# A change to a kernel

A Trainium2 kernel in raw Bass. Each change is traced through the code before it is run; then its result is given, and at the end why.

## The inputs

From the reference program:

~~~python
D_MODEL = 2048
BATCH = 1
SEQ = 256
DEPTH = 1
SSM_WIDTH = D_MODEL // 2
SSM_GROUP = 16
SSM_GROUPS = SSM_WIDTH // SSM_GROUP
SSM_STATE = 64
DT_MIN = 0.001
DT_MAX = 0.1
ATTN_HEADS = 8
HEAD_DIM = 128
ATTN_WIDTH = ATTN_HEADS * HEAD_DIM
MOBA_BLOCK = 256
MOBA_TOPK = 3
Q_BLOCK = 128
REL_BUCKETS = 32
REL_MAX_DIST = 128
D_FF = 4 * D_MODEL
N_MOD = 6
EPS = 1e-6
NEG_INF = -1e30
IN_WIDTH = SSM_WIDTH + 3 * ATTN_WIDTH + 2 * D_MODEL
D_RNN = 2048
N_RNN_BLOCKS = 8
RNN_BLOCK = D_RNN // N_RNN_BLOCKS
CONV_WIDTH = 4
LRU_C = 8.0
N_Q_HEADS = 32
N_KV_HEADS = 4
HEAD_DIM_2 = 64
Q_GROUP = N_Q_HEADS // N_KV_HEADS
WINDOW = 128
ATTN_BLOCK = 128
ROPE_THETA = 10000.0
D_FF_2 = 4 * D_MODEL
RMS_EPS = 1e-6
NEG_INF_2 = -1e30
IN_SPLITS = (D_RNN, D_RNN, N_Q_HEADS * HEAD_DIM_2, N_KV_HEADS * HEAD_DIM_2, N_KV_HEADS * HEAD_DIM_2, D_MODEL, D_MODEL)
IN_OFFSETS = tuple(int(o) for o in np.cumsum(IN_SPLITS)[:-1])
D_IN = int(sum(IN_SPLITS))
_drawn_inputs = setup_inputs
def setup_inputs(seed=0):
    out = dict(first_inputs(seed))
    for name, value in second_inputs(seed + 1).items():
        if name != "x":
            out[name + "_2"] = value
    return out
def setup_inputs(seed=0):
    import zlib
    import numpy as np
    out = dict(_drawn_inputs(seed))
    spreads = {}
    factors = {'rel_bias': 2.681,
     'norm_mix_g': 8.0,
     'ssm_a_re': 64.0,
     'ssm_a_im': 64.0,
     'ssm_log_dt': 64.0,
     'ssm_b_re': 64.0,
     'ssm_b_im': 64.0,
     'ssm_c_re': 64.0,
     'ssm_c_im': 64.0,
     'b_glu': 35.349,
     'norm_mlp_g': 5.078,
     'b_rg_a_2': 61.472,
     'b_rg_x_2': 8.0,
     'attn_sinks_2': 4.004,
     'conv_b_2': 3.519}
    for name, (base, spread) in spreads.items():
        noise = np.random.default_rng([zlib.crc32(name.encode()), seed]).standard_normal(out[name].shape)
        drawn = base * np.exp(spread * noise) if base else spread * noise
        out[name] = __import__('jax').numpy.asarray(drawn.astype(out[name].dtype))
    for name, factor in factors.items():
        out[name] = (out[name] * factor).astype(out[name].dtype)
    return out
~~~

## The kernel

This version passes the check below. Parts that the changes do not touch are left out, as marked.

~~~python
from contextlib import ExitStack
import math
import numpy as np
import concourse.bass as bass
from concourse import mybir
from concourse.alu_op_type import AluOpType as ALU
F32 = mybir.dt.float32
F32R = mybir.dt.float32r
I32 = mybir.dt.int32
ACT = mybir.ActivationFunctionType
AX = mybir.AxisListType.X
P = 128
# ... lines 13 to 17 left out
LOOK = 3
# ... lines 19 to 117 left out
def program(nc, ctx, I, out, scr_x, scr_b):
# ... lines 119 to 306 left out
        panel("w_out", i, w2("w_out"), 0, 16, i * 512, mg, lambda k: (mg_ready, k // 4 + 1), (evac_v["res1"], i + 1))
    def ffn(W1, W2, src, ready, hidden, c0, name2, freed2):
        for ch in range(4):
            for i in range(4):
                j = c0 + 4 * ch + i
                panel("ff1", j, W1, 0, 16, ch * 2048 + i * 512, src, ready, (evac_v["hid"], j + 1))
            for i in range(4):
                panel(name2, 4 * ch + i, W2, ch * 16, 16, i * 512, hidden,
                      lambda k, j=c0 + 4 * ch: (hid_ready, j + k // 4 + 1), freed2(4 * ch + i), True)
    ffn(w2("w_ff1"), w2("w_ff2"), h2, lambda k: (h2_ready, k + 1), hid, 0, "ff2",
        lambda i: (evac_v["ff"], i + 1))
    for i in range(4):
        panel("conv", i, w_in2, 0, 16, i * 512, H if i > 1 else HU,
              (lambda k: (H_ready, k + 1)) if i > 1 else (lambda k: (hu_ready, k + 1)), (evac_v["conv"], i + 1))
    by_H = lambda k: (H_ready, k + 1)
    def roped_panel(i):
        if i:
            panel("Q", i - 1, w_in2, 0, 16, 3584 + i * 512, H, by_H, (q_v, 2 * i + 1), True)
        else:
            panel("KV", 0, w_in2, 0, 16, 6144, H, by_H, (q_v, 1), True)
    for i in range(4):
        rg_panel("rg_a", i, I["w_rg_a_2"], (ra_a, 3 * i + 1))
        roped_panel(i)
        rg_panel("rg_x", i, I["w_rg_x_2"], (rx_a, i + 1))
        panel("yr", i, w_in2, 0, 16, 2048 + i * 512, H, by_H, (yr_a, 3 * i + 1))
    roped_panel(4)
    for i in range(4):
        panel("gr", i, w_in2, 0, 16, 6656 + i * 512, H, by_H, (evac_a["gr"], i + 1), True)
    for i in range(4):
        panel("rp", i, w2("w_rnn_proj_2"), 0, 16, i * 512, xc, lambda k: (yr_ready, k // 4 + 1), (evac_v["rp"], i + 1), True)
    for i in range(4):
        panel("gt", i, w_in2, 0, 16, 8704 + i * 512, H, by_H, (evac_a["gt"], i + 1), True)
    for i in range(4):
        panel("ap", i, w2("w_attn_proj_2"), 0, 16, i * 512, YA, lambda k: (YA_ready, k // 4 + 1), (evac_v["ap"], i + 1), True)
    for i in range(4):
        panel("wo2", i, w2("w_out_2"), 0, 16, i * 512, MG, lambda k: (mg_ready, 4 + k // 4 + 1), (evac_a["wo"], i + 1), True)
    ffn(w2("w_mlp_up_2"), w2("w_mlp_down_2"), H2, lambda k: (H2_ready, k + 1), HID, 16, "o", lambda i: (evac_v["o"], i + 1))
    assert len(unit_src) == NW
    for i in (0,):
        first, second = (x for x in panels if x.name == "ff1" and x.i in (i, i + 1))
        o = first.ids[0]
        turns = [o + t for t in (0, 8, 1, 9, 2, 10, 3, 11, 4, 5, 6, 7, 12, 13, 14, 15)]
        unit_src[o:o + 16], panel_of[o:o + 16] = [unit_src[n] for n in turns], [panel_of[n] for n in turns]
        for x in (first, second):
            x.ids = [n for n in range(o, o + 16) if panel_of[n] is x]
    end_of = {(x.name, x.i): x.last for x in panels}
    ends = {x.last: x for x in panels}
    place = {id(x): n for n, x in enumerate(panels)}
    order = {id(x): n for n, x in enumerate(x for x in panels if x.name not in ("KV", "Q"))}
    for x in panels:
        if x.two_sums:
            x.bank = 4 * (x.i % 2)
        elif x.name in ("o", "conv") or x.name == "ff2" and x.i < 12:
            x.bank = 2 * (x.i % 4)
        elif x.name in ("KV", "Q"):
            x.bank = 4
        elif x.name == "ff2":
            x.bank = 2 * (x.i % 2)
        else:
            x.bank = 2 * (order[id(x)] % 2)
    def passed(name, i):
        return unit_done, end_of[name, i] + 1
    wada = w2("w_ada")
    units = []
    acc_groups = [(2, 0), (2, 1), (3, 0), (3, 1), (4, 0), (4, 1), (5, 0), (5, 1)]
    def ada_src(g, q, kt):
        return wada[kt * P:(kt + 1) * P, g * D + q * 1024:g * D + q * 1024 + 1024].rearrange("p (k n) -> p k n", k=1)
    def weight_unit(n):
        return "w", n, 4 if panel_of[n].nk == 4 else 2, unit_src[n]
    for a in range(NADA):
        units.append(("row", a, 1, ada_src(a % 2, a // 32, a % 32 // 2)))
        units += [weight_unit(n) for n in EARLY.get(a, ())]
    NSTART = len(units)
    extra = [("acc", 16 * n + kt, 1, ada_src(g, q, kt)) for n, (g, q) in enumerate(acc_groups) for kt in range(16)]
    def close_at(n):
        while True:
            x = panel_of[n]
            if x.units < 8 or x.name in ("glu", "ps", "pa"):
                return n, 7
            if 2 <= x.ids.index(n) < 5 and (x.name != "ff1" or x.i > 1):
                return n, panels[place[id(x)] + 1].bank
            n += 1
    xs_, ys_ = zip(*ADAP)
    resume, closes = 0, []
    for n in range(NEARLY, NW):
        units.append(weight_unit(n))
        late = int(np.interp(n, xs_, ys_)) - 128 + len(extra)
        for e in range(min(1 if late < 4 else 2, late) if n >= resume else 0):
# ... lines 395 to 401 stand in the diff
    at_ada = [j for j, u in enumerate(units[:NSTART]) if u[0] != "w"]
    TICKS = []
    for a in range(NADA):
        TICKS += [a - NADA] + ([TAKEN[a]] if a in TAKEN else [])
    TICKS += range(len(TAKEN), NW)
    def prepared(n):
        if n < 0:
            return [at_ada[n + NADA]] + [at_unit[i] for i in EARLY.get(n + NADA, ())]
        if n < len(TAKEN):
            return []
        first = max(NSTART, at_unit[min(n - 1 + LOOK, NW - 1)] + 1)
# ... lines 413 to 418 stand in the diff
    rstd1 = PS[:, 4, T:2 * T]
    def norm_tile(k):
        return PS[:, ((2, 3, 5) if k < 8 else (5, 6, 7))[k % 8 % 3], 0:T]
    pair = lambda i, a, b: {i: fv(a, 1024), i + 1: fv(b, 1024)}
    tables, outputs = pair(RAWN, E0, E0 + 1024), pair(RAWN + 2, CT, CT + 1024)
    more = ((0, NXN, tables, None), (NXN, NWIDE, {**tables, **outputs}, (x_copied, 8)), (NWIDE, NSTART, outputs, (x_copied, 8)),
            (at_unit[97], at_unit[440], pair(RAWN, V, V + 1024), (y_done, 16)))
    def time_of(j):
        return next((t for t in more if t[0] <= j < t[1]), None)
    place_of, latest = [], [-1] * STAGES
    for j in range(len(units)):
        t = time_of(j)
        i = min([*range(RAWN), *(t[2] if t else ())], key=lambda i: latest[i])
        place_of.append(i)
        latest[i] = j
    def slot(j):
        return place_of[j]
    users = [[j for j in range(len(units)) if slot(j) == i] for i in range(STAGES)]
    nth = {j: n for u in users for n, j in enumerate(u)}
    def words(j):
        i = slot(j)
        return raw[:, i, :] if i < RAWN else time_of(j)[2][i]
    def before(j):
        return users[slot(j)][nth[j] - 1] if nth[j] else None
    def consumed(j):
        kind, n = units[j][0], units[j][1]
        return {"w": lo_done, "acc": acc_done, "row": row_done}[kind], n + 1
    def landed(j):
        return raw_in[slot(j)], 16 * (nth[j] + 1)
    def modacc_at(g, q):
        return modacc, acc_groups.index((g, q)) + 1
    def sync_program():
        for j, (kind, n, nk, src) in enumerate(units):
            if before(j) is not None:
                sp.wait_ge(*consumed(before(j)))
            if slot(j) >= RAWN and time_of(j)[3] and (before(j) is None or time_of(j) is not time_of(before(j))):
                sp.wait_ge(*time_of(j)[3])
            sp.dma_start(words(j).rearrange("p (k n) -> p k n", k=nk), src).then_inc(raw_in[slot(j)], 16)
        for q in range(4):
            for i in range(2):
                sp.wait_ge(f_out, 2 * q + i + 1)
                sp.dma_start(out[0, i * P:(i + 1) * P, q * 512:q * 512 + 512], Xt[:, i, q * 512:q * 512 + 512]).then_inc(out_saved, 16)
        sp.wait_ge(out_saved, 128)
        sp.wait_ge(x_saved, 16)
        sp.wait_ge(bias_saved, 16)
    X_TURN, COLUMNS, STD1, FACTOR1 = -NADA + 6, -NADA + 10, -NADA + 13, -NADA + 28
    B_TURN, MATRICES_C = -NADA + 11, len(TAKEN) + 2
    MATRIX = (-NADA + 17, -NADA + 18, -NADA + 19, -NADA + 37)
    MATRIX_TURN = (-NADA + 23, -NADA + 26, -NADA + 30, -NADA + 40)
    ROW_CLOSE, NORM1 = [-33, len(TAKEN)], [-32, len(TAKEN) + 1]
    def tensor_program():
        free = {b: (h_ready, 8) if b in (2, 3) else None for b in range(8)}
        def wait_bank(b):
            if free[b] is not None:
                pe.wait_ge(*free[b])
        def condition():
            pe.wait_ge(c_in, 32)
            pe.transpose(PS[:, 6, 0:16], S0[0:16, :], ident[0:16, 0:16]).then_inc(p_once.sem, 1)
        def columns():
            pe.wait_ge(small_in, 16 * 18)
            pe.wait_ge(*v_once.at("ldt"))
            for i, (S, n) in enumerate(((S0, 128), (S1, 128), (S2, 112), (S3, 96))):
                t = pe.transpose(PS[:, 7, i * 128:i * 128 + n], S[0:n, :], ident[0:n, 0:n])
            t.then_inc(p_once.sem, 1)
        def bias():
            pe.wait_ge(hot_in, 64)
            pe.wait_ge(*a_once.at("cols"))
            pe.matmul(PS[0:8, 7, 0:384], relb[0:32, :], hot[0:32, :], start=True, stop=True).then_inc(p_once.sem, 1)
            free[7] = v_once.at("row0")
        def x_turn():
            pe.wait_ge(x_in, 32)
            pe.wait_ge(*v_once.at("cact"))
            for f2 in range(8):
                bank = 4 + f2 % 3
                if f2 >= 3:
                    pe.wait_ge(x_copied, f2 - 2)
                for i in range(2):
                    for j in range(2):
                        kt = 2 * f2 + j
                        t = pe.transpose(PS[:, bank, j * T + i * P:j * T + i * P + P], xn[:, i, kt * P:(kt + 1) * P], ident[:, :])
# ... lines 499 to 502 left out
        def stats(point, src, made, read, bank=4):
# ... lines 504 to 875 left out
        def side(n):
# ... lines 877 to 895 left out
            for g, t in enumerate(close_tick):
                if n == t:
                    new.append((acc_fold if g else acc_close)(g, close_bank[g]))
# ... lines 899 to 935 left out
    def vector_program():
# ... lines 937 to 1089 left out
            for s in range(2):
                hs = slice(64 * s, 64 * s + 64)
                t = v.tensor_tensor(xh[hs, :, s, :], m_[hs, 0], m_[hs, 1], op)
            t.then_inc(b_made, 1)
        def matrices_c():
            spread = F[:, CT:CT + 2048].rearrange("p (c f s n) -> p c f s n", c=2, f=8, s=2)
            v.wait_ge(row_done, 64)
            v.wait_ge(bc_in, 64)
            v.wait_ge(hot_in, 64)
            for ci in range(2):
                for s in range(2):
                    t = v.tensor_scalar(spread[:, ci, :, s, :], csr[:, ci, :].rearrange("p (f n) -> p f n", f=8),
                                        part[:, 1 + s:2 + s], 1.0 if ci == 0 else -1.0, ALU.mult, ALU.mult)
                t.then_inc(c_masked, 1)
                yield
            for i in range(4):
                yield
            bc = lambda x: x.unsqueeze(2).broadcast_to([P, 32, 32])
            by_t = lambda x: x.rearrange("p (t m) -> p t m", t=32)
            c0, c1 = (by_t(fv(CT + 1024 * ci, 1024)) for ci in range(2))
            n0, n1 = (by_t(x) for x in ct2_)
            t0, t1 = by_t(xh_[0]), by_t(xh_[1])
            v.wait_ge(m_copied, 12)
            v.wait_ge(m_turned, 13)
            v.tensor_tensor(t0, c1, bc(ai), ALU.mult)
            v.tensor_tensor(n0, c0, bc(ar), ALU.mult).then_inc(v_own, 1)
            made = vt.one()
            yield
            v.wait_ge(v_own, made)
            v.tensor_tensor(n0, n0, t0, ALU.add)
            yield
            v.tensor_tensor(t1, c0, bc(ai), ALU.mult)
            v.tensor_tensor(n1, c1, bc(ar), ALU.mult).then_inc(v_own, 1)
            made = vt.one()
            yield
            v.wait_ge(v_own, made)
            v.tensor_tensor(n1, n1, t1, ALU.subtract).then_inc(v_once.sem, 1)
        def norm1(q):
            s8 = slice(8 * q, 8 * q + 8)
            tile = norm_tile
            v.wait_ge(modrow, q + 1)
            if q == 0:
                v.wait_ge(m_copied, 6)
            v.scalar_tensor_tensor(A1[:, s8], mod[:, 16 + 8 * q:24 + 8 * q], 1.0, cols[:, C_G1 + 8 * q:C_G1 + 8 * q + 8],
                                   ALU.add, ALU.mult).then_inc(v_own, 1)
            v.wait_ge(v_own, vt.one())
            v.wait_ge(*p_once.at("stat1"))
            v.wait_ge(*a_once.at("b"))
            for n in range(10):
                if n > 1:
                    k = 8 * q + n - 2
                    v.wait_ge(n1_hi, k + 1)
                    v.scalar_tensor_tensor(h.lo(k), tile(k), mod[:, k:k + 1], h.hi(k).bitcast(F32),
                                           ALU.add, ALU.subtract).then_inc(h_ready, 1)
                if n < 8:
                    k = 8 * q + n
                    if n > 2:
                        v.wait_ge(h_ready, k - 2)
                    v.scalar_tensor_tensor(tile(k), X3[:, k, :], A1[:, k:k + 1], rstd1, ALU.mult, ALU.mult).then_inc(n1_scaled, 1)
                if n == 9:
                    yield
        def factor1():
            v.wait_ge(*a_once.at("std1"))
            v.reciprocal(rt1, sd1).then_inc(v_own, 1)
            v.wait_ge(v_own, vt.one())
            for i in range(2):
                t = v.tensor_scalar(diag1[:, i * P:i * P + P], ident[:, :], rt1[:, i:i + 1], None, ALU.mult)
            t.then_inc(v_once.sem, 1)
        def rows_added(q):
            yield
            v.wait_ge(row_turned, q + 1)
            for g in range(2):
                o = 16 * g + 8 * q
                by_part = lambda a: a.rearrange("p (r c) -> p r c", r=4)
                sums = PS[:, row_close_bank[q], 8 * g:8 * g + 8].rearrange("p (c r) -> p r c", c=2)
                t = v.tensor_tensor(by_part(mod[:, o:o + 8]), sums, by_part(cols[:, C_BADA + o:C_BADA + o + 8]), ALU.add)
            t.then_inc(modrow, 1)
        def modulation(g):
            o = acc_groups[g][0] * 16 + acc_groups[g][1] * 8
            yield
# ... lines 1170 to 1177 stand in the diff
            v.wait_ge(v_own, vt.one())
# ... lines 1179 to 1184 stand in the diff
            v.wait_ge(acc_turned, g + 1)
            for q in range(4):
                rows_, sums = slice(32 * q, 32 * q + 32), PS[32 * q:32 * q + 32, bank, 0:32].rearrange("p (k b) -> p b k", b=4)
                t = v.tensor_tensor(mod[rows_, o:o + 8], sums[:, q, :], cols[rows_, C_BADA + o:C_BADA + o + 8], ALU.add)
            t.then_inc(modacc, 1)
        def ssm():
            for i in range(16):
                ft, j0 = i // 2, i % 2 * 2
                Ec, Es = etable(ft)
                cc, sn = Ec[:, j0:j0 + 2, :], Es[:, j0:j0 + 2, :]
                z, bu = zz_[i % 2], pairs_bu
                yield from ssm_pause(4 * i)
                if j0 == 0:
                    v.wait_ge(*e_at(ft))
                v.wait_ge(bu_done, i + 1)
                if i > 1:
                    v.wait_ge(z_used, i - 1)
                v.tensor_tensor(z[:, :, 0, :], bu[:, :, 1, :], sn, ALU.mult)
                v.tensor_tensor(z[:, :, 1, :], bu[:, :, 0, :], sn, ALU.mult).then_inc(rot_done, 1)
                v.wait_ge(rot_done, 2 * i + 1)
                v.tensor_tensor(bu, bu, cc.unsqueeze(2).broadcast_to([P, 2, 2, HALF]), ALU.mult).then_inc(rot_done, 1)
                yield from ssm_pause(4 * i + 1)
                v.wait_ge(rot_done, 2 * i + 2)
                v.tensor_tensor(bu[:, :, 0, :], bu[:, :, 0, :], z[:, :, 0, :], ALU.add).then_inc(v_own, 1)
                first = vt.one()
                v.tensor_tensor(bu[:, :, 1, :], bu[:, :, 1, :], z[:, :, 1, :], ALU.subtract).then_inc(v_own, 1)
                second = vt.one()
                for c in range(2):
                    v.wait_ge(v_own, (first, second)[c])
                    for e in range(2):
                        k = 2 * i + e
                        t = v.tensor_tensor_scan(z[:, e, c, :], mag2[:, k:k + 1].broadcast_to([P, HALF]), bu[:, e, c, :], 0.0, ALU.mult, ALU.add)
                t.then_inc(scan_done, 1)
                for p in (2, 3):
                    yield from ssm_pause(4 * i + p)
        def gelu(ft):
            yb = 6 + ft % 2
            x, g = ss[:, :], PS[:, yb, T:2 * T]
            v.wait_ge(y_done, 2 * ft + 2)
            if ft:
                v.wait_ge(yg_ready, ft)
            in_turn = lambda a: a.rearrange("p (c e) -> p c e", e=2)
            v.scalar_tensor_tensor(in_turn(x), in_turn(u3[:, ft, :]), cols[:, C_SD + ft:C_SD + ft + 1],
                                   PS[:, yb, 0:T].rearrange("p (e c) -> p c e", e=2), ALU.mult, ALU.add).then_inc(gelu_v, 1)
            yield
            yield
            v.wait_ge(gelu_a, 3 * ft + 1)
            v.scalar_tensor_tensor(g, g, 1.0, x, ALU.add, ALU.mult).then_inc(gelu_v, 1)
            yield
            yield
            v.wait_ge(gelu_a, 3 * ft + 2)
            v.scalar_tensor_tensor(g, g, 1.0, x, ALU.add, ALU.mult).then_inc(gelu_v, 1)
            yield
            yield
            v.wait_ge(gelu_a, 3 * ft + 3)
            v.scalar_tensor_tensor(yg.lo(ft), g, 0.5, yg.hi(ft).bitcast(F32), ALU.mult, ALU.subtract).then_inc(yg_ready, 1)
        def head(hd):
            w, ba = awv[:, hd % 3, :], 4 + hd % 3
            s_, mx, sm = w[:, 0:384], w[:, 768:770], w[:, 770:772]
            yield
            v.wait_ge(sc_done, hd + 1)
            v.wait_ge(bh_copied, 4)
            if hd > 2:
                v.wait_ge(av_done, hd - 2)
            v.scalar_tensor_tensor(s_[:, 0:256], PS[:, ba, 0:256], SCALE1, bh[:, hd, :], ALU.mult, ALU.add).then_inc(v_own, 1)
            first = vt.one()
            v.scalar_tensor_tensor(s_[:, 256:384], PS[:, ba, 256:384], SCALE1, bh[:, hd, 128:256], ALU.mult, ALU.add).then_inc(v_own, 1)
            second = vt.one()
            v.wait_ge(v_own, first)
            v.tensor_reduce(mx[:, 0:1], s_[:, 0:256], AX, ALU.max, negate=True)
            v.wait_ge(v_own, second)
            v.tensor_reduce(mx[:, 1:2], s_[:, 256:384], AX, ALU.max, negate=True).then_inc(max_done, 1)
            yield
            yield
            v.wait_ge(exp_done, hd + 1)
            v.reciprocal(sm, sm).then_inc(v_own, 1)
            v.wait_ge(v_own, vt.one())
            v.tensor_scalar(s_[:, 0:256], s_[:, 0:256], sm[:, 0:1], None, ALU.mult)
            v.tensor_scalar(s_[:, 256:384], s_[:, 256:384], sm[:, 1:2], None, ALU.mult).then_inc(prob_done, 1)
            for i in range(5):
# ... lines 1265 to 1656 left out
                    v.scalar_tensor_tensor(xr3[:, n, :], PS[:, 4 + n // 2 % 4, o:o + T], gpo[:, n:n + 1], xr3[:, n, :],
                                           ALU.mult, ALU.add).then_inc(n4_v, 1)
                if n > 1:
                    k = n - 2
                    v.wait_ge(n4_hi, k + 1)
                    v.scalar_tensor_tensor(H2.lo(k), xr3[:, k, :], gmp[:, k:k + 1], H2.hi(k).bitcast(F32),
                                           ALU.mult, ALU.subtract).then_inc(H2_ready, 1)
                if n > 4 and n % 2:
                    yield
            for p in range(4):
                yield
                yield
                add_squares(p, SQ_X)
        def token_factors():
            yield
            v.wait_ge(*p_once.at("stat4b"))
            v.tensor_scalar(rs4, PS[:, 4, 0:2], 1.0 / D, 1e-6, ALU.mult, ALU.add).then_inc(v_own, 1)
            v.wait_ge(v_own, vt.one())
            v.reciprocal(rs2, rs4).then_inc(v_own, 1)
            v.wait_ge(v_own, vt.one())
            yield
            v.tensor_tensor(rs4, rs2, rs2, ALU.mult).then_inc(v_once.sem, 1)
        def finale():
            v.wait_ge(f_sq, 8)
            v.tensor_reduce(rsf, sqs.rearrange("p (q i) -> p i q", i=2), AX, ALU.add).then_inc(v_own, 1)
            v.wait_ge(v_own, vt.one())
            v.wait_ge(*v_once.at("rs4"))
            v.tensor_tensor(rsf, rsf, rs4, ALU.mult).then_inc(v_once.sem, 1)
            v.wait_ge(*a_once.at("stdf"))
            v.reciprocal(rsf, rsf).then_inc(v_once.sem, 1)
            v.wait_ge(*v_once.at("msr"))
            v.tensor_tensor(rsf, rsf, rs2, ALU.mult).then_inc(v_once.sem, 1)
            v.wait_ge(*v_once.at("rstdf"))
            v.wait_ge(f_copied, 8)
            for q in range(4):
                v.wait_ge(*((f_scaled, q + 1) if q < 3 else (o3_scaled, 1)))
                for i in range(2):
                    c = slice(q * 512, q * 512 + 512)
                    og = Ot[:, i, c] if q < 3 else og3[:, i, :]
                    v.scalar_tensor_tensor(Xt[:, i, c], og, rsf[:, i:i + 1], Xt[:, i, c], ALU.mult, ALU.add).then_inc(f_out, 1)
        def partial_sum(idx, j):
            g, kt = idx // 16, idx % 16
            a = aacc[:, :]
            r = words(j)
            v.wait_ge(*landed(j))
            if kt == 0:
                if g == 0:
                    v.wait_ge(row_turned, 2)
                elif g == 1:
                    v.wait_ge(acc_turned, 1)
                else:
                    v.wait_ge(acc_folded, g - 1)
                v.tensor_scalar(a, r, cact[:, 0:1], None, ALU.mult).then_inc(acc_done, 1)
            else:
                v.wait_ge(acc_done, idx)
                v.scalar_tensor_tensor(a, r, cact[:, kt:kt + 1], a, ALU.mult, ALU.add).then_inc(acc_done, 1)
        def main(n):
            if n == -NADA:
                setup()
            for j in prepared(n):
                kind, i = units[j][0], units[j][1]
                if kind == "acc":
                    partial_sum(i, j)
                elif kind == "w":
                    v.wait_ge(hi_done, i + 1)
                    v.tensor_tensor(wlo[:, i % SPN, :], words(j), whi[:, i % SPN, :].bitcast(F32), ALU.subtract).then_inc(lo_done, 1)
        def side(n):
            new = []
            if n == -NADA + 6:
                widened()
            if n == -NADA + 10:
                angles()
            if n == -NADA + 13:
                new.append(parameters())
            if n == FACTOR1:
                bias()
                factor1()
            if n in MATRIX:
                matrix(MATRIX.index(n))
            if n == MATRICES_C:
# ... lines 1737 to 1743 stand in the diff
                new.append(norm1(NORM1.index(n)))
            if n == SSM0:
                new.append(ssm())
            new += [gelu(ft) for ft in range(8) if n == phase_tick(13 + 8 * ft)]
            x = ends.get(n)
            if x is not None:
                new += evacuation(x)
            new += [head(hd) for hd in range(8) if n == HEAD_TICK[hd]]
            if n == end_of["w_out", 3]:
                new.append(norm2())
            if n == end_of["w_out", 3] + 5:
                new.append(rope_tables())
            if n == SOFTPLUS_TICK:
                new.append(softplus())
            new += [pair(pr) for pr in range(16) if n == PAIR_TICK[pr]]
            new += [merged(i) for i in range(4) if n == MERGE_TICK[i]]
            if n == PAIR_TICK[15] + 8:
                new.append(residual_norm())
            if n == end_of["wo2", 3]:
                new.append(norm4())
            if n == end_of["ff1", 19] + 2:
                new.append(token_factors())
            return new
        def evacuation(x):
            i = x.i
            if x.name == "u" or x.name == "ga" and i < 3:
                return [both_halves(x)]
            if x.name == "glu":
                return [glu(i, x)]
            if x.name == "ps":
                return [gate1(x, GA, evac_v["ps"])]
            if x.name == "pa":
                return [gate2(x, GB, GA, evac_v["pa"], evac_v["ps"], mg, 0)]
            if x.name == "w_out":
                return [residual(x, mod[:, 32:48], evac_v["res1"], SQ_RES1)]
            if x.name == "ff1":
                return [hidden(x, hid if i < 16 else HID)]
            if x.name == "ff2":
                return [added_f(x), residual_f(i - 12), before_norm3(i - 12)] if i > 11 else [added_f(x)]
            if x.name == "conv":
                return [convolve(x)]
            if x.name == "rg_a":
                return [gate_a(i)]
            if x.name == "rg_x":
                return [scan(i)]
            if x.name == "yr":
                return [gelu2(i)]
            if x.name in ("Q", "KV"):
                return [rope(x)]
            if x.name == "rp":
                return [gate1(x, 0, evac_v["rp"])]
            if x.name == "ap":
                return [gate2(x, GT, 0, evac_v["ap"], evac_v["rp"], MG, 4)]
            if x.name == "o":
                return [added_o(x)]
            return []
        woven(TICKS, main, side)
        finale()
    def scalar_program():
        a = act
        def setup():
            a.dma_start(ident[:, :], I["c_ident"]).then_inc(c_in, 16)
            a.dma_start(S0[0:16, :], rows("c")).then_inc(c_in, 16)
            for i in range(2):
                a.dma_start(xn[:, i, :], I["x"][0, i * P:(i + 1) * P, :]).then_inc(x_in, 16)
            for i, name in enumerate(("ssm_b_re", "ssm_b_im")):
                a.dma_start(bnat[32 * i:32 * i + 32, :], I[name].rearrange("o (t s) n p -> (o t) (s n p)", s=2)).then_inc(bc_in, 16)
            a.wait_ge(*v_once.at("eps"))
            a.activation(der[:, 14, 1:2], eps[:, 0:1], ACT.Tanh)
            a.wait_ge(*p_once.at("c"))
            a.activation(th_c, PS[:, 6, 0:16], ACT.Tanh, scale=0.5).then_inc(a_once.sem, 1)
        def columns():
            a.wait_ge(*p_once.at("cols"))
            for i, n in enumerate((128, 128, 112, 96)):
                t = a.copy(cols[:, i * 128:i * 128 + n], PS[:, 7, i * 128:i * 128 + n])
            t.then_inc(a_once.sem, 1)
            a.wait_ge(*a_once.at("cols"))
            a.activation(dt_, col(C_LD, 32), ACT.Exp).then_inc(a_once.sem, 1)
            a.wait_ge(*v_once.at("mag_arg"))
            a.activation(mag, a_, ACT.Exp).then_inc(a_once.sem, 1)
# ... lines 1824 to 2481 left out
~~~

## The check

Each version is built for the chip and then run in the instruction-level simulator with its race detector on. The run must end, and the outputs must be finite and agree with the reference within bounds. A version can fail by a data race, a semaphore race, a deadlock, NaN or inf, wrong values, a read of memory that it has not written, or a refusal by the build. The simulator fills memory that was never written with NaN and refuses most reads of bytes that still belong to an earlier tile. The race detector takes semaphore waits and drains, with what follows from them, as order. Queue order serves between TensorE's matmuls and transposes, except in the row-tile case below; on another engine it does not order a compute instruction's write after an earlier compute instruction's read, whatever the distance. It also counts as data races, when nothing orders them, two engines on one PSUM bank and 32-partition quadrant, reads included; two matmuls from different row tiles of one tiling mode into one bank and quadrant; and two Pool instructions in which different Q7 cores both read or both write the same 16 partitions, the cores being counted from each operand's start partition. A wait on an engine's compute instruction covers its earlier compute instructions. Most reads of SBUF or PSUM bytes last written under another tensor's name are refused, padding included.

## Change 1, to the kernel above

~~~diff
--- before.py
+++ after.py
@@ -387,15 +387,14 @@
                 return n, panels[place[id(x)] + 1].bank
             n += 1
     xs_, ys_ = zip(*ADAP)
-    resume, closes = 0, []
+    closes = []
     for n in range(NEARLY, NW):
         units.append(weight_unit(n))
         late = int(np.interp(n, xs_, ys_)) - 128 + len(extra)
-        for e in range(min(1 if late < 4 else 2, late) if n >= resume else 0):
+        for e in range(min(1 if late < 4 else 2, late)):
             units.append(extra.pop(0))
             if len(extra) % 16 == 0:
                 closes.append(close_at(n - LOOK + 1 + LAG))
-                resume = closes[-1][0] + LOOK + 1
                 break
     assert not extra
     at_unit = {u[1]: j for j, u in enumerate(units) if u[0] == "w"}
@@ -413,6 +412,7 @@
         return range(first, at_unit[min(n + LOOK, NW - 1)] + 1)
     acc_tick = {units[j][1]: n for n in TICKS for j in prepared(n) if units[j][0] == "acc"}
     close_tick = [n for n, bank in closes]
+    fold_tick = {acc_tick[16 * g + 15]: g for g in range(1, 8)}
     assert all(acc_tick[16 * g + 15] < close_tick[g] for g in range(8))
     close_bank = [bank for n, bank in closes]
     row_bank, row_close_bank = (0, 7), (2, 5)
@@ -1170,8 +1170,6 @@
             v.wait_ge(acc_turned, g + 1)
             v.tensor_tensor(mod[:, o:o + 8], PS[:, close_bank[g], 0:8], cols[:, C_BADA + o:C_BADA + o + 8], ALU.add).then_inc(modacc, 1)
         def folding(g):
-            o = acc_groups[g][0] * 16 + acc_groups[g][1] * 8
-            bank = close_bank[g]
             v.wait_ge(y_done, 16)
             v.wait_ge(acc_done, 16 * g + 16)
             v.transpose(turned32, aacc[:, :]).then_inc(v_own, 1)
@@ -1179,6 +1177,9 @@
             if g > 1:
                 v.wait_ge(acc_turned, g)
             v.tensor_reduce(folded, turned32.rearrange("p (b c) -> p b c", c=32), AX, ALU.add).then_inc(acc_folded, 1)
+        def folded_added(g):
+            o = acc_groups[g][0] * 16 + acc_groups[g][1] * 8
+            bank = close_bank[g]
             yield
             yield
             yield
@@ -1737,7 +1738,9 @@
                 new.append(matrices_c())
             for g, t in enumerate(close_tick):
                 if n == t:
-                    new.append(folding(g) if g else modulation(g))
+                    new.append(folded_added(g) if g else modulation(g))
+            if n in fold_tick:
+                folding(fold_tick[n])
             if n in ROW_CLOSE:
                 new.append(rows_added(ROW_CLOSE.index(n)))
             if n in NORM1:
~~~

### Trace

1. The hunks in order.
 - Unit list: `resume` goes, so `acc` units are no longer withheld after a group closes. This moves staging slots and `acc_tick`.
 - New dictionary `fold_tick`, from the tick of each group's sixteenth partial sum to g, for g = 1..7.
 - `folding(g)` loses `o` and `bank`, which it used only after its yields.
 - The yields and the PSUM addition move to the generator `folded_added(g)`.
 - The vector `side(n)` starts `folded_added` at the close tick and calls `folding` at the fold tick.

2. Is `folding` still a generator, so that a bare call would issue nothing? Its body is now waits, `v.transpose(turned32, aacc...)`, the `v_own` wait and `v.tensor_reduce(folded, ...)`, with no yield. The call issues them at once. `folded_added` holds the yields and defines `o` and `bank` itself. The names close.

3. Unit order. After weight n the list takes at most two sums, and `break` fires when a group is complete. `prepared(n)` starts just after weight n-1+LOOK and ends at weight n+LOOK. With LOOK = 3, tick 100 takes the extras after weight 102, then weight 103. A group's end and the next group's start therefore lie in different ticks, and two groups cannot share a fold tick. `assert not extra` can only be eased by removing a pause.

4. Could group g+1 overwrite `aacc` before it is folded? For g = 2, kt = 0, `partial_sum` executes `v.wait_ge(acc_folded, g - 1)`, value 1, met by group 1's reduce. That reduce follows the transpose through `v.wait_ge(v_own, vt.one())`. Group 7 waits for 6, met by group 6's reduce. Formerly that reduce came at the close tick, which is why the pause existed; now VectorE issues it at the group's own last tick, before the next group's first sum. The wait is satisfied by earlier instructions of the same queue, and it is a real semaphore order.

5. Group 0 to group 1 is different: `elif g == 1: v.wait_ge(acc_turned, 1)`, met by TensorE at `close_tick[0]`. VectorE at tick t has by then made the low parts of weights through t+2. Can TensorE reach the close with those? It depends on how far `close_at(n - LOOK + 1 + LAG)` lies beyond the next extra. LAG and ADAP are left out. The gap between groups is at least one tick, and longer where the interpolated target rises slowly. A cycle here is possible but not shown.

6. `folded` is read by TensorE's fold. For g = 2 the reduce waits `acc_turned` ≥ 2, which covers group 0's close and group 1's fold; for g = 7 it waits for 7. The overwrite is ordered. Progress: sixteen sums at two a tick need eight ticks, so group g's fold is at least eight ticks after group g-1's, and sixteen at one a tick. `close_at` usually moves on by only a few units to positions 2 to 4 of a panel, except across the interleaved `ff1` panels 0 and 1, which it skips. The look-ahead adds slack. No printed number makes a cycle.

7. `turned32` is written by transpose g after reduce g-1 read it. Group g's first sum waited for `acc_folded` g-1 on this same engine, so the write after read is ordered for g ≥ 2; group 1 is the first use.

8. `v.wait_ge(y_done, 16)` now comes earlier. Could it block VectorE while `ssm()` still has instructions to issue? The wait stands before the transpose as before, and the fold moves ahead by the close delay. Whether group 1's last sum lies after the sixteenth y depends on ADAP, SSM0 and `ssm_pause`, which are left out.

9. Does `main(n)` precede `side(n)` on a tick? `woven` is left out. If it does, `acc_done` 16g+16 is already issued when `folding` waits for it.

10. PSUM addition: `folded_added` keeps `v.wait_ge(acc_turned, g + 1)` and the same bank, and increments `modacc` once. Partition-quadrant slices read one PSUM operand each, unchanged. Slots: `before`, `consumed` and `landed` are recomputed from the new list, so staging reuse stays guarded by `lo_done`, `acc_done` or `row_done`.

11. Forecast: the data orders close. The riskiest access is the next group's overwrite of `aacc`, closed by `v.wait_ge(acc_folded, g - 1)`. What remains is a possible deadlock at `acc_turned` 1, at a later `acc_turned` g, or at `y_done`, which no printed line establishes. Passing is the likelier outcome, deadlock the first alternative.

Verdict before the run: it passes the check (chance of passing: 62 in 100).

### Result

The version deadlocked.

~~~text
DeadlockException: Deadlock detected!
simulate(): machine quiescent with 13 timeline(s) still parked — deadlock:
  Core 0: DVE waits for PE, PE waits for DVE.
  Core 0: DVE is stuck at I-22844 (TensorScalarPtr, kernel.py:1710): acc_turned (Sem144) is 0 and must be >= 1. PE I-4751 (Matmult, kernel.py:559) would add 1, but comes 67 instructions after I-4679, where PE is stuck; 7 more instructions would add to it.
  Core 0: PE is stuck at I-4679 (EventSemaphore, just before kernel.py:655): scan_done (Sem172) is 13 and must be >= 14. DVE I-22855 (TensorScalarPtr, kernel.py:1217) would add 1, but comes 7 instructions after I-22844, where DVE is stuck; 2 more instructions would add to it.
  Core 0: SP is stuck at I-378 (D
~~~

## Trying a fix

Step 5 found this: group 1's first sum parks DVE on `acc_turned` 1. PE's closing `Matmult` lies behind its `scan_done` 14 wait, whose increment follows DVE's parked instruction. Removing `resume` exposed it; only group 0's pause must return, since later groups wait on `acc_folded`.

~~~diff
--- before.py
+++ after.py
@@ -388,12 +388,14 @@
             n += 1
     xs_, ys_ = zip(*ADAP)
-    closes = []
+    resume, closes = 0, []
     for n in range(NEARLY, NW):
         units.append(weight_unit(n))
         late = int(np.interp(n, xs_, ys_)) - 128 + len(extra)
-        for e in range(min(1 if late < 4 else 2, late)):
+        for e in range(min(1 if late < 4 else 2, late) if n >= resume else 0):
             units.append(extra.pop(0))
             if len(extra) % 16 == 0:
                 closes.append(close_at(n - LOOK + 1 + LAG))
+                if len(closes) == 1:
+                    resume = closes[0][0] + LOOK + 1
                 break
     assert not extra
~~~

Group 1's first sum now falls at least one tick after group 0's close, as in the passing kernel, so TensorE can reach that close. Groups 1 to 7 keep the early fold and no pause. The remaining risk is a second deadlock: group 1's earlier wait for `y_done` 16, or a later fold's wait for `acc_turned` g when `close_at` jumps over a panel. `assert not extra` is no tighter than before. Chance of passing: 68 in 100.

The patched version passed the check.

The run confirms that holding back group 1's first sum ends the deadlock, and that neither `y_done` 16 nor a later `acc_turned` g blocks the early folds; the patched version was not run on a chip. The patch cures the fault. It gives up the pause's removal after group 0 only; the early fold and the unpaused groups from 2 on stay. Group 1's first sum comes two or more ticks after the close. That TensorE can reach the close by then rests on lines of its program that are left out; the run bears it out.

## Why change 1 failed

A wait that another engine meets may be issued only where that engine can reach the increment without anything queued behind the wait. This rests on in-order issue and on the two waits that the message reports; the line with TensorE's wait for `scan_done` is left out of the listing.

Before the change, `resume = closes[-1][0] + LOOK + 1` protected group 1's first sum: a sum listed after that weight falls at tick close+2.

A chip would hang too: the code's waits form the cycle, and the Trainium skill's hang guide lists an unsatisfiable set of semaphore waits as a cause of kernel hangs.

The trace in hindsight. Step 5 found the exact wait, then left it as "possible but not shown", and step 11 forecast a pass. The unchecked assumption was that the gap between groups might cover the close.

The printed code argued against it. `close_at(n - LOOK + 1 + LAG)` never moves back and may move on to a later position or panel, whereas the next extra may follow the very next weight. The deleted `resume` held sums back past that close. `ssm()` on the same VectorE queue, with `scan_done`, supplied the other half of the cycle, which step 5 did not look for. The values of LAG and ADAP are not printed, so the exact tick is not computable.

Step 4's orders hold, but its "which is why the pause existed" is incomplete, because the pause also held group 1's first sum back past the close of group 0. The further doubts, `y_done` in step 8 and a later `acc_turned` g in step 11, did not come about in the patched version, which keeps the early `folding` with both waits.

To carry over. When a change removes a delay between groups of work, check each group's first wait separately: a group whose wait is met by another engine's later step still needs the delay if that engine cannot reach the step without work queued behind the wait, even if the others' waits are now met on their own queue.
